# A change to a kernel

A Trainium2 kernel in Tile. Each change is traced through the code before it is run; then its result is given, and at the end why.

## The inputs

From the reference program:

~~~python
D_MODEL = 2048
BATCH = 1
SEQ = 512
DEPTH = 2
DEC_BATCH = 8
DEC_SEQ = 8
PAST_LEN = 2048
PAGE_SIZE = 128
HEAD_DIM = 128
MEM_HEADS = 4
MEM_WIDTH = MEM_HEADS * HEAD_DIM
N_MEM = 256
MIX_WIDTH = D_MODEL - MEM_WIDTH
N_A_LAYERS = DEPTH // 2
N_B_LAYERS = DEPTH - N_A_LAYERS
CONV_CH = MIX_WIDTH
CONV_WIDTH = 31
B_GROUPS = ((128, 1), (512, 4), (2048, 16))
N_GROUPS = len(B_GROUPS)
B_HEADS_PER_GROUP = MIX_WIDTH // (N_GROUPS * HEAD_DIM)
B_HEADS = N_GROUPS * B_HEADS_PER_GROUP
B_OUT = B_HEADS_PER_GROUP * HEAD_DIM
REL_BUCKETS = 32
REL_MAX_DIST = max(w for w, _ in B_GROUPS)
Q_BLOCK = 128
LN_EPS = 1e-5
ALPHA = (2 * DEPTH) ** 0.25
BETA = (8 * DEPTH) ** -0.25
NEG_INF = -1e30
A_IN_WIDTH = 3 * CONV_CH + 2 * MEM_WIDTH
B_IN_WIDTH = B_HEADS * HEAD_DIM + B_OUT + 2 * MEM_WIDTH
kernel_name = 'yoco_conformer_dilated_attn_decoder_step'
_drawn_inputs = setup_inputs
def setup_inputs(seed: int = 0) -> dict:
    key = jax.random.key(seed)
    ks = iter(jax.random.split(key, 32))
    f32 = jnp.float32
    def nrm(shape, scale):
        return jax.random.normal(next(ks), shape, f32) * scale
    kv_scale = jnp.array([1.0, BETA], f32)
    inp = {}
    inp['x_prompt'] = nrm((BATCH, SEQ, D_MODEL), 1.0)
    inp['x_sample'] = nrm((DEC_BATCH, DEC_SEQ, D_MODEL), 1.0)
    inp['state_conv'] = nrm((N_A_LAYERS, DEC_BATCH, CONV_WIDTH - 1, CONV_CH), 0.5)
    for g, (w, _) in enumerate(B_GROUPS):
        inp['state_kv_g%d' % g] = nrm((DEC_BATCH, min(w, PAST_LEN), 2, B_HEADS_PER_GROUP, HEAD_DIM), 1.0) * kv_scale[None, None, :, None, None]
    inp['cache_mem_kv'] = nrm((DEPTH, DEC_BATCH, N_MEM, 2, MEM_HEADS, HEAD_DIM), 1.0) * kv_scale[None, None, None, :, None, None]
    inp['mem_prompt'] = nrm((BATCH, N_MEM, D_MODEL), 1.0)
    inp['a_w_in'] = nrm((N_A_LAYERS, D_MODEL, A_IN_WIDTH), D_MODEL ** -0.5)
    inp['a_w_dw'] = nrm((N_A_LAYERS, CONV_WIDTH, CONV_CH), CONV_WIDTH ** -0.5)
    inp['a_b_dw'] = nrm((N_A_LAYERS, CONV_CH), 0.01)
    inp['a_cn_g'] = 1.0 + nrm((N_A_LAYERS, CONV_CH), 0.01)
    inp['a_cn_b'] = nrm((N_A_LAYERS, CONV_CH), 0.01)
    inp['a_w_out'] = nrm((N_A_LAYERS, CONV_CH + MEM_WIDTH, D_MODEL), (CONV_CH + MEM_WIDTH) ** -0.5 * BETA)
    inp['b_w_in'] = nrm((N_B_LAYERS, D_MODEL, B_IN_WIDTH), D_MODEL ** -0.5)
    inp['b_w_out'] = nrm((N_B_LAYERS, B_OUT + MEM_WIDTH, D_MODEL), (B_OUT + MEM_WIDTH) ** -0.5 * BETA)
    inp['w_kv_shared'] = (nrm((D_MODEL, 2, B_HEADS * HEAD_DIM), D_MODEL ** -0.5) * kv_scale[None, :, None]).reshape(D_MODEL, 2 * B_HEADS * HEAD_DIM)
    inp['w_mem_kv'] = (nrm((DEPTH, D_MODEL, 2, MEM_WIDTH), D_MODEL ** -0.5) * kv_scale[None, None, :, None]).reshape(DEPTH, D_MODEL, 2 * MEM_WIDTH)
    inp['rel_bias'] = nrm((REL_BUCKETS, B_HEADS), 0.5)
    inp['ln_g'] = 1.0 + nrm((DEPTH, D_MODEL), 0.01)
    inp['ln_b'] = nrm((DEPTH, D_MODEL), 0.01)
    return inp
def setup_inputs(seed=0):
    import zlib
    import numpy as np
    out = dict(_drawn_inputs(seed))
    spreads = {}
    factors = {'cache_mem_kv': 5.265,
     'a_b_dw': 8.0,
     'a_cn_g': 8.0,
     'a_cn_b': 8.0,
     'b_w_in': 4.0,
     'b_w_out': 3.917,
     'rel_bias': 8.0,
     'ln_g': 3.924,
     'ln_b': 3.993}
    for name, (base, spread) in spreads.items():
        noise = np.random.default_rng([zlib.crc32(name.encode()), seed]).standard_normal(out[name].shape)
        drawn = base * np.exp(spread * noise) if base else spread * noise
        out[name] = jnp.asarray(drawn.astype(out[name].dtype))
    for name, factor in factors.items():
        out[name] = (out[name] * factor).astype(out[name].dtype)
    return out
~~~

## The kernel

This version passes the check below. Parts that the changes do not touch are left out, as marked.

~~~python
import math
from collections import deque
from contextlib import ExitStack
import numpy as np
import concourse.bass as bass
import concourse.tile as tile
from concourse import mybir
from concourse._compat import with_exitstack
F32 = mybir.dt.float32
F32R = mybir.dt.float32r
AF = mybir.ActivationFunctionType
OP = mybir.AluOpType
AX = mybir.AxisListType
D = 2048
KT = 16
TP, TS = 512, 64
T = TP + TS
# ... lines 18 to 23 stand in the diff
ALPHA = 4 ** 0.25
EPS = 1e-5
SCALE = HD ** -0.5
NEG = -1e30
LOWEST = -3.0e38
# ... lines 29 to 31 left out
GW = (W0, W1, W2)
# ... lines 33 to 38 left out
def _onehots():
    def vec(js, d):
        js = np.asarray(js)
        row = np.where((js >= 0) & (js <= 128), _bucket(d * np.clip(js, 0, 128)), 32)
# ... lines 43 to 57 left out
def trunk(ctx, tc, xt, memt, wm, wa, wao, wb, wbo, cst, scv, kc, rest, mc, relb, oneh,
# ... lines 59 to 61 left out
    cpool = ctx.enter_context(tc.tile_pool(name="cpool", bufs=1))
# ... lines 63 to 65 left out
    psum = ctx.enter_context(tc.tile_pool(name="psum", bufs=1, space=bass.MemoryType.PSUM))
    names = [0]
    def u(shape, dt=F32, name="u"):
        names[0] += 1
        return U.tile(list(shape), dt, tag="u", name=f"{name}{names[0]}")
    def small(n, name="s"):
        names[0] += 1
        return spool.tile([128, n], F32, tag="s", padded_shape=[128, 8], name=f"{name}{names[0]}")
    def at(shape=(128, 512)):
        names[0] += 1
        return psum.tile(list(shape), F32, tag="at", bufs=4, name=f"at{names[0]}")
# ... lines 77 to 80 left out
    ident = consts[:, 0:128]
    dw = consts[:, 128:500]
    b_dw, cn_g, cn_b = (consts[:, 500 + 12 * i:512 + 12 * i] for i in range(3))
    lng = [consts[:, 536 + 16 * i:552 + 16 * i] for i in range(2)]
    lnb = [consts[:, 568 + 16 * i:584 + 16 * i] for i in range(2)]
    ones = cpool.tile([128, 128], F32, name="ones")
    nc.gpsimd.memset(ones, 1.0)
    eps = cpool.tile([128, 1], F32, name="eps")
# ... lines 89 to 91 left out
    for t_ in qe + pe:
        nc.gpsimd.memset(t_, 0.0)
    def diag(t_, lo=0, n=4):
# ... lines 95 to 97 left out
    class Unit:
        def __init__(self, slab, nk, hi, lo, chunks, evac, ready=None, keep=False, cost=0.3):
            self.slab, self.nk, self.hi, self.lo = slab, nk, hi, lo
            self.chunks, self.evac, self.ready, self.keep, self.cost = chunks, evac, ready, keep, cost
    steps, quarters, halves = [], [], []
    raws, splits = {}, {}
    state = dict(dma=0, hi=0, split=0, pos=0, avail=0.0, extra=0.0)
    lanes = [deque(), deque(), deque()]
    bg = deque()
    hooks = {}
    def add_quarters(*uns):
        hid = {}
        for un in uns:
# ... lines 111 to 118 left out
    def add_unit(*uns):
        add_quarters(*uns)
        n = uns[0].nk // 4
        for q in range(n):
            for un in uns:
                steps.append((un, q, range(len(un.chunks)), q == n - 1))
    def add_two(ua, ub):
        for un in (ua, ub):
# ... lines 127 to 133 left out
    def issue_dma(upto):
        while state["dma"] < min(upto, len(halves)):
            i = state["dma"]
            un, h = halves[i]
# ... lines 138 to 144 left out
    def issue_hi(upto):
        while state["hi"] < min(upto, len(quarters)):
            i = state["hi"]
            un, q, hidx = quarters[i]
            issue_dma(hidx + 1)
            r = raws[hidx][:, (q % 2) * 512:(q % 2) * 512 + 512]
            if un.keep:
                state["keep"] = state.get("keep", 0) + 1
                f_ = extra if state["keep"] <= 2 else u
# ... lines 154 to 160 left out
    def issue_split(upto):
        while state["split"] < min(upto, len(quarters)):
# ... lines 163 to 165 left out
            if lo is None:
                lo = wpool.tile([128, 512], F32R, tag="wl", bufs=4, name=f"wl{i}")
            nc.vector.tensor_tensor(lo, r, cast(hi), op=OP.subtract)
            splits[i] = (hi, lo)
            state["split"] += 1
            state["avail"] -= 0.6
    def stage_lanes():
        for ln in lanes:
            if ln:
                try:
                    state["avail"] -= next(ln[0]) or 0.0
# ... lines 177 to 183 stand in the diff
        for ln in (lanes if lane is None else [lanes[lane]]):
            while ln:
                for _ in ln.popleft():
                    pass
    def run_steps(upto=None):
        upto = len(steps) if upto is None else upto
        while state["pos"] < upto:
            i = state["pos"]
            un, q, cs, last = steps[i]
            if not hasattr(un, "ps"):
                names[0] += 1
                un.ps = psum.tile([128, 2, 512], F32, tag="pp", bufs=2, name=f"pp{names[0]}")
            qi = un.qi[q]
            issue_split(qi + 1)
            issue_dma(quarters[qi][2] + (6 if "s" in scopes else 2))
            hi, lo = splits[qi]
            for kk in range(4):
                k = q * 4 + kk
                if un.ready:
                    for c in cs:
                        un.ready(k, c)
                w = (hi[:, kk * 128:(kk + 1) * 128], lo[:, kk * 128:(kk + 1) * 128])
                for a, (wi, xs) in enumerate(((0, un.hi), (0, un.lo), (1, un.hi))):
                    for c in cs:
                        c0, n = un.chunks[c]
                        nc.tensor.matmul(un.ps[:, c, :n], w[wi], xs[k][:, c0:c0 + n],
                                         start=(k == 0 and a == 0), stop=(k == un.nk - 1 and a == 2))
            state["avail"] += sum(un.chunks[c][1] for c in cs) * 12 / 2400 + state["extra"]
            for f in hooks.pop(i, []):
                f()
            top = max(v.qi[w_] for v, w_, _, _ in steps[i:i + 4]) + 1
            issue_hi(top)
            issue_split(max(v.qi[w_] for v, w_, _, _ in steps[i:i + 3]) + 1)
            if i and steps[i - 1][3]:
# ... lines 218 to 224 stand in the diff
        un = steps[state["pos"] - 1][0]
        if un.evac:
            un.evac(un.ps)
            un.evac = None
            state["avail"] -= un.cost
    C576 = [(0, 288), (288, 288)]
    CPS = [(0, 256), (256, 320)]
    def cols(ps, n=288):
        return ps[:, :, 0:n]
    def two(t_, n=288):
# ... lines 235 to 242 left out
    def open_extra(first=True):
# ... lines 244 to 253 left out
    def chunk_load():
        while cstate["load"] < min(cstate["use"] + 2, cstate["limit"]):
            i = cstate["load"]
            src = chunk_list[i]
# ... lines 258 to 262 left out
    def chunk_next():
        chunk_load()
        i = cstate["use"]
        t_ = ctiles.pop(i)
        cstate["use"] += 1
        return t_
    for l_ in range(2):
        for p_ in range(2):
            for c in range(4):
                chunk_list.append(mc[l_, p_, c])
    for p_ in range(2):
        for c in list(range(1, 13)) + [0] + list(range(13, 26)):
            chunk_list.append(kc[p_, c])
    copies = [(o_rest[i], rest[i]) for i in range(32)] + [(o_kc[p_, c], kc[p_, c]) for p_ in range(2) for c in range(26)]
    def copy_some():
        if copies:
            nc.sync.dma_start(*copies.pop(0))
    def extra(shape, dt, name):
        names[0] += 1
        return kvp[0].tile(list(shape), dt, tag="x", name=f"{name}{names[0]}")
    def split_f32r(src, shape, name, other=False):
        hi = (extra if other else u)(shape, F32R, name + "h")
        lo = (extra if other else u)(shape, F32R, name + "l")
        nc.scalar.copy(hi, src)
        nc.vector.tensor_tensor(lo, src, cast(hi), op=OP.subtract)
        return hi, lo
# ... lines 289 to 306 left out
    def mem_kv_units(l, his, los, kt, vt, spill=None):
        def evac(e):
            def f(ps):
# ... lines 310 to 319 left out
                if spill is not None:
                    nc.gpsimd.dma_start(spill[e], t_)
                elif e >= 4:
                    if h % 2 == 0:
                        v = u([128, 2, 2, HD], name="mv")
                        vt[h], vt[h + 1] = v[:, 0], v[:, 1]
                    def tr():
                        values(t_, vt[h])
                        yield
# ... lines 329 to 336 stand in the diff
        for c in range(2):
            p = at()
            nc.tensor.matmul(p[:, :288], ones, s[:, c * 288:(c + 1) * 288], start=True, stop=True)
            ps.append(p)
        return ps
    def mem_prompt(q, kt, vt, h, sink):
        for half in range(2):
            lg = at()
# ... lines 345 to 347 left out
            nm, sm, rs = small(2), small(2), small(2)
            nc.vector.reduce_max(nm, lg.rearrange("p (a n) -> p a n", a=2), axis=AX.X, negate=True)
            P = u([128, 512], name="mp")
            for a in range(2):
                nc.scalar.activation(P[:, a * 256:(a + 1) * 256], lg[:, a * 256:(a + 1) * 256], AF.Exp,
                                     bias=nm[:, a:a + 1], accum_out=sm[:, a:a + 1])
# ... lines 354 to 381 left out
    def mem_sample(qs, pair, sink):
# ... lines 383 to 394 left out
        nm, sm, rs = small(1), small(1), small(1)
# ... lines 396 to 407 left out
        for kk in range(2):
            cv = chunk_next().rearrange("p (r d) -> p r d", d=HD)
# ... lines 410 to 421 left out
    def bias_task():
        rb = u([33, 12], name="rb")
        nc.gpsimd.memset(rb[32:33, :], NEG)
        nc.gpsimd.dma_start(rb[0:32, :], relb)
        oh = [u([33, w], name="oh") for w in GW]
        off = 0
        for g in range(3):
            nc.gpsimd.dma_start(oh[g], oneh[:, off:off + GW[g]])
            off += GW[g]
        mt = u([128, 512], name="mt")
        nc.gpsimd.memset(mt, NEG)
        md = tc.dram_tile([128, 512], F32, name="md")
        nc.gpsimd.dma_start(md, mt)
        for p_ in range(2):
            nc.gpsimd.dma_start(tl_[p_, :, 128:640], md)
            nc.gpsimd.dma_start(tl_[p_, :, 640:1152], md)
            nc.gpsimd.dma_start(tl_[p_, :, 1152:1664], md)
            nc.gpsimd.dma_start(tl_[p_, :, 1664:1856], md[:, 0:192])
        yield
        for h in range(4):
            sc = []
            for g in range(3):
                p = at()
                nc.tensor.matmul(p[:, :GW[g]], rb[:, g * 4 + h:g * 4 + h + 1].to_broadcast([33, 128]), oh[g],
                                 start=True, stop=True)
                t_ = u([128, GW[g]], name="bt")
                nc.scalar.copy(t_, p[:, :GW[g]])
                d_ = tc.dram_tile([128, GW[g]], F32, name=f"bd{h}{g}")
                nc.gpsimd.dma_start(d_, t_)
                sc.append(d_)
                yield
            R = 512
            for r in range(4):
                o = (h * 4 + r) * 128 * R
                nc.gpsimd.dma_start(dram(tp_, o, [[32 * R, 4], [R, 32], [1, 256]]),
                                    dram(sc[0], 127 + r * (W0 - 1), [[0, 4], [4 * (W0 - 1), 32], [1, 256]]))
                nc.gpsimd.dma_start(tp_[h, r, 0:32, 0:128], md[0:32, 0:128])
            for g, w in ((1, W1), (2, W2)):
                nc.gpsimd.dma_start(
                    dram(tp_, h * 4 * 128 * R + 128 * (g + 1), [[128 * R, 4], [R, 128], [1, 128]]),
                    dram(sc[g], 127, [[0, 4], [w - 1, 128], [1, 128]]))
            yield
            pr, h2 = divmod(h, 2)
# ... lines 465 to 479 left out
    xh, xl = [None] * KT, [None] * KT
# ... lines 481 to 485 left out
        xh[k], xl[k] = split_f32r(xraw.pop(k), [128, T], "x")
    kmem, vmem = [None] * 4, [None] * 4
    mem_kv_units(0, memh, meml, kmem, vmem)
    n_memkv = len(steps)
# ... lines 490 to 493 left out
    later, cst_ = {}, {}
    cps = cpool.tile([128, NCT, HIST], F32, name="cps")
# ... lines 496 to 502 left out
    def ev_ga(j):
        def f(ps):
            ep = u([128, HIST + TP], name="ep")
            es = u([128, 8, HIST + 8], name="es")
            nc.vector.memset(ep[:, 0:HIST], 0.0)
            nc.sync.dma_start(es, scv[j])
            g = sg.pop(j)
            nc.vector.tensor_tensor(ep[:, HIST:].rearrange("p (c n) -> p c n", c=2), cols(ps, 256),
                                    g[:, 0:TP].rearrange("p (c n) -> p c n", c=2), op=OP.mult)
            nc.vector.tensor_tensor(es[:, :, HIST:], ps[:, 1, 256:320].rearrange("p (b s) -> p b s", b=8),
                                    g[:, TP:].rearrange("p (b s) -> p b s", b=8), op=OP.mult)
# ... lines 514 to 538 stand in the diff
                for c in range(2):
                    nc.vector.tensor_scalar(cst_["shift"][:, c * 288:(c + 1) * 288], ps_[c][:, :288], 1.0 / 128, None,
                                            op0=OP.mult)
                nc.vector.tensor_tensor(cv, cv, cst_["shift"], op=OP.subtract)
            def square():
                cst_["sq"] = u([128, T], name="sq")
                nc.scalar.activation(cst_["sq"], cv, AF.Square)
                if j == 0:
                    cst_["s1"] = u([128, T], name="s1")
                    nc.vector.tensor_copy(cst_["s1"], cv)
                    cst_["s2"] = cst_.pop("sq")
                else:
                    nc.vector.tensor_tensor(cst_["s1"], cst_["s1"], cv, op=OP.add)
            def square2():
# ... lines 553 to 561 stand in the diff
    def ev_qm(h):
        def f(ps):
# ... lines 564 to 575 stand in the diff
            if outs[h] is None:
# ... lines 577 to 582 stand in the diff
            for h in range(4):
                yield from mem_prompt(q[h], kt[h], vt[h], h, sink)
        def t2():
# ... lines 586 to 633 stand in the diff
            nc.vector.tensor_tensor(z, z, cst_["mean"], op=OP.subtract)
            nc.vector.tensor_tensor(z, z, cst_["rstd"], op=OP.mult)
            nc.scalar.activation(z, z, AF.Silu, bias=cn_b[:, j:j + 1], scale=cn_g[:, j:j + 1])
        def gate():
            nc.vector.tensor_tensor(z, z, gt[j], op=OP.mult)
            f_ = extra if j in (6, 7, 8) else u
            cath[j] = f_([128, T], F32R, "cath")
            nc.scalar.copy(cath[j], z)
        def low():
            f_ = extra if j in (6, 7, 8) else u
# ... lines 644 to 662 stand in the diff
    def ev_out(e, xhs, xls, key):
        st = ln.setdefault(key, {})
        def f(ps):
            r = rr[e] = u([128, T], name="r")
            nc.vector.scalar_tensor_tensor(two(r), two(cast(xhs[e])), ALPHA, cols(ps), op0=OP.mult, op1=OP.add)
            nc.vector.scalar_tensor_tensor(r, cast(xls[e]), ALPHA, r, op0=OP.mult, op1=OP.add)
            if e == 0:
                ps_ = colsum(r)
                st["shift"] = u([128, T], name="shift")
                for c in range(2):
                    nc.vector.tensor_scalar(st["shift"][:, c * 288:(c + 1) * 288], ps_[c][:, :288], 1.0 / 128, None,
                                            op0=OP.mult)
            nc.vector.tensor_tensor(r, r, st["shift"], op=OP.subtract)
            sq = u([128, T], name="sq")
            nc.scalar.activation(sq, r, AF.Square)
            if e == 0:
                st["s1"] = u([128, T], name="s1")
# ... lines 680 to 696 stand in the diff
        def __init__(self, d, order):
            self.d, self.order = d, order
        def __getitem__(self, k):
            return self.d[self.order[k]]
# ... lines 701 to 708 stand in the diff
        hooks.setdefault(n_out - 20 + 2 * j, []).append(lambda j=j: ld_mem1(j))
        hooks.setdefault(n_out - 17 + 2 * j, []).append(lambda j=j: sp_mem1(j))
    kmem1, vmem1 = [None] * 4, [None] * 4
    spill = tc.dram_tile([8, 128, NMEM], F32, name="spill")
    mem_kv_units(1, memh1, meml1, kmem1, vmem1, spill)
    def fetch_mem():
# ... lines 715 to 724 left out
        for i in range(2):
# ... lines 726 to 729 left out
            yield
        mem_tasks(qmb, kmem1, vmem1, gmb, mob, 4)
    n_fill = len(steps)
    yh, yl = [None] * KT, [None] * KT
    ydone = set()
# ... lines 735 to 750 stand in the diff
    B_Q, B_GT, B_QM, B_GM, B_K, B_V = 0, 12, 16, 20, 24, 36
    q_, k_, v_ = {}, {}, {}
    qn, kn, vn = {}, {}, {}
    oo = [None] * 4
    def cls_view(t_):
        return t_.rearrange("p (r c i) -> p r c i", r=4, c=2)
    def ps_cls(ps):
        return cols(ps, 256).rearrange("p c (i r) -> p r c i", r=4)
    def ev_q(g, h):
        pr, h2 = divmod(h, 2)
# ... lines 761 to 768 left out
    def ev_kv(kind, g, h):
        pr, h2 = divmod(h, 2)
        def f(ps):
# ... lines 772 to 781 left out
            nc.gpsimd.dma_start(o_kv[kind, g, h], t_)
            if kind == 0:
                k_[g, h] = t_
            else:
                def tr():
                    yield
                    p = at()
                    for b in range(4):
                        nc.tensor.transpose(p[:, b * 128:(b + 1) * 128], t_[:, b * 128:(b + 1) * 128], ident)
# ... lines 791 to 797 stand in the diff
        def ldb(r):
            bias[r] = u([128, 512], name="pb")
            nc.sync.dma_start(bias[r], tp_[h, r])
        ldb(0)
        yield
        pt0 = [u([128, 4, 4, 32], name="pt0") for _ in range(2)]
        acc = None
        accv = None
        for r in range(4):
# ... lines 807 to 821 left out
            mx, nm, sm, rs = small(1), small(1), small(1), small(1)
# ... lines 823 to 848 left out
                                     pt0[half][:, a].rearrange("p r i -> p (r i)"),
                                     start=False, stop=(a == 3 and half == 1), skip_group_check=True)
        if oo[h] is None:
            oo[h] = u([128, T], name="oo")
        nc.scalar.copy(oo[h][:, 0:TP].rearrange("p (a i r) -> p a r i", a=4, r=4), accv)
# ... lines 854 to 859 stand in the diff
        nc.vector.tensor_copy(oo[h][:, t0:t0 + n], src)
    sres = {}
    def sample_keys(pr):
        L = [u([128, n], name="L") for n in (320, 512, 512, 512)]
        sres[pr] = L
        for i, (c0, n) in enumerate(((0, 320), (320, 512), (832, 512), (1344, 512))):
            nc.sync.dma_start(L[i], tl_[pr, :, c0:c0 + n])
        for g in range(3):
            nc.vector.tensor_copy(diag(qe[g]), qn[pr][:, g].rearrange("p h (a b s) -> p (h a) b s", a=2, b=4))
# ... lines 869 to 884 left out
    def sample_rest(pr):
# ... lines 886 to 901 left out
        nm, sm, rs = small(1), small(4), small(1)
# ... lines 903 to 923 left out
        for i in range(13):
            if i < 12:
                weights(i + 1)
            cv = chunk_next().rearrange("p (r d) -> p r d", d=HD)
# ... lines 928 to 938 left out
        for h2 in range(2):
            src = vn[pr][:, h2].rearrange("p g n -> p (g n)")
# ... lines 941 to 951 left out
        for rg in range(4):
            h2 = rg // 2
            nc.tensor.matmul(acc[32 * rg:32 * rg + 32, 0:128], nwt[0:64, 128 + rg * 32:128 + rg * 32 + 32],
                             nvt[0:64, 256 + h2 * 128:256 + (h2 + 1) * 128],
# ... lines 956 to 966 stand in the diff
            for lane, t_ in tasks:
                lanes[lane].append(t_)
        return g
    def mark(pr):
        vdone[pr] = True
        yield 0.0
    qmb, gmb, mob, gtb = [None] * 4, [None] * 4, [None] * 4, [None] * 4
    def ev_qmb(h):
        def f(ps):
# ... lines 976 to 981 left out
    def unit_b(row, ev, ch=CPS):
        return Unit(wb[row], KT, yh, yl, ch, ev, (lambda k, c: y_ready(k, c if ch is C576 else None)), cost=0.2)
# ... lines 984 to 988 left out
    for pr in range(2):
        hs = (2 * pr, 2 * pr + 1)
        for h in hs:
            for g in range(3):
                ev = ev_q(g, h)
                if h % 2 and g == 2:
                    ev = chain(ev, (1, every(2, sample_keys(pr))))
                add_unit(unit_b(B_Q + g * 4 + h, ev))
        for h in hs:
            for g in range(3):
                ev = ev_kv(0, g, h)
                if h % 2 and g == 2:
                    ev = chain(ev, (1, every(2 - pr, sample_rest(pr))))
                add_unit(unit_b(B_K + g * 4 + h, ev))
        for h in hs:
            for g in range(3):
                ev = ev_kv(1, g, h)
                if g == 2:
                    ev = chain(ev, (0, prompt_attn(h)))
                    if h % 2:
# ... lines 1009 to 1023 stand in the diff
    ld_mem(0)
    issue_dma(1)
    ld_mem(1)
    issue_dma(2)
    for j in range(2, 8):
        ld_mem(j)
    for q in range(4):
# ... lines 1031 to 1035 left out
    run_steps(n_memkv)
    scopes.pop("s")[0].close()
    open_kv()
    run_steps(n_mem - 8)
    chunk_load()
    run_steps(n_mem + 1)
# ... lines 1042 to 1048 stand in the diff
    run_steps(n_gate + 4)
    while bg:
        one_bg()
    nc.gpsimd.dma_start(o_cp, cps)
    run_steps(n_out)
    finish_evac()
    for k in range(KT):
        xh[k] = xl[k] = None
    cath.clear()
# ... lines 1058 to 1064 stand in the diff
            a_, b_ = ln_a(e, c)
            bg.append(a_)
            if prev:
                bg.append(prev)
            prev = b_
    bg.append(prev)
    state["extra"] = 0.3
    run_steps(n_fill + 16)
    while bg:
        one_bg()
    state["extra"] = 0.0
# ... lines 1076 to 1096 stand in the diff
    from concourse.bass_utils import run_bass_kernel_spmd as _run
    a = {k: np.asarray(v) for k, v in inputs.items()}
    f4 = np.float32
    def slabs(w):
        k, e = w.shape
        return np.ascontiguousarray(w.reshape(k // 128, 128, e // 128, 128).transpose(2, 1, 0, 3)).reshape(
            e // 128, 128, k)
    x = np.concatenate([a["x_prompt"].reshape(TP, D), a["x_sample"].reshape(TS, D)], 0)
    xt = np.ascontiguousarray(x.reshape(T, KT, 128).transpose(2, 1, 0))
    memt = np.ascontiguousarray(a["mem_prompt"].reshape(NMEM, KT, 128).transpose(2, 1, 0))
    wm = np.stack([slabs(a["w_mem_kv"][l]) for l in range(2)])
    wa = slabs(a["a_w_in"][0])
    wao = a["a_w_out"][0]
    wao = slabs(np.concatenate([wao[CH:], wao[:CH]], 0))
    wb = np.concatenate([slabs(a["b_w_in"][0]), slabs(a["w_kv_shared"])], 0)
    wbo = a["b_w_out"][0]
    wbo = slabs(np.concatenate([wbo[512:], wbo[:512]], 0))
    def chan(v, n):
        return np.ascontiguousarray(v.reshape(n, 128).T)
    dw = a["a_w_dw"][0].reshape(TAPS, NCT, 128).transpose(2, 1, 0).reshape(128, NCT * TAPS)
# ... lines 1117 to 1160 left out
    cs = r["o_cs"][..., 8:].transpose(2, 3, 0, 1).reshape(1, 8, HIST, CH)
# ... lines 1162 to 1170 left out
    ok = r["o_kc"]
# ... lines 1172 to 1177 left out
    s1 = np.empty((2, 2, 2, 2, 4, 128, 4, HD), f4)
    s1[:, 0] = ok[:, 1:5].reshape(2, 4, 128, 2, 2, 4, 128).transpose(0, 3, 4, 1, 6, 5, 2)
    s1[:, 1] = ok[:, 14:18].reshape(2, 4, 128, 2, 2, 4, HD).transpose(0, 3, 4, 5, 2, 1, 6)
    s2 = np.empty((2, 2, 2, 2, 4, 128, 8, HD), f4)
# ... lines 1182 to 1190 left out
    mem = r["o_mem"].reshape(2, 2, 4, 128, NMEM).transpose(0, 4, 1, 2, 3)[:, None]
    return (np.ascontiguousarray(y[:TP])[None], y[TP:].reshape(8, 8, D), cp, cs, g_p[0], g_s[0], g_p[1], g_s[1],
            g_p[2], g_s[2], np.ascontiguousarray(mem))
~~~

## The check

Each version is built for the chip and then run in the instruction-level simulator with its race detector on. The run must end, and the outputs must be finite and agree with the reference within bounds. A version can fail by a data race, a semaphore race, a deadlock, NaN or inf, wrong values, a read of memory that it has not written, or a refusal by the build. The simulator fills memory that was never written with NaN and refuses most reads of bytes that still belong to an earlier tile. Tile gives a tile its slot at its first write; tiles of one tag take their slots in the order in which the code first writes them, while other ready work may be reordered; a deadlock over slots is found when the kernel is built.

## Change 1, to the kernel above

~~~diff
--- before.py
+++ after.py
@@ -18,6 +18,8 @@
 NMEM = 256
 HD = 128
 CH = 1536
+ORDER = "p p qm p qm p qm qm p gm gm p gm gm mem p gt p gt gt p gt p gt gt p gt p gt"
+N_EARLY = ORDER.split().count("gt")
 NCT = CH // 128
 TAPS = 31
 HIST = TAPS - 1
@@ -177,7 +179,10 @@
                 except StopIteration:
                     ln.popleft()
     def one_bg():
-        c, f = bg.popleft()
+        it = bg.popleft()
+        while len(it) > 2 and not it[2]():
+            stage_lanes()
+        c, f = it[:2]
         f()
         state["avail"] -= c
     def drain(lane=None):
@@ -218,7 +223,7 @@
                 finish_evac()
             stage_lanes()
             state["avail"] = min(state["avail"], 4.0)
-            while bg and state["avail"] > 0:
+            while bg and state["avail"] > 0 and (len(bg[0]) < 3 or bg[0][2]()):
                 one_bg()
             state["pos"] += 1
     def finish_evac():
@@ -329,8 +334,10 @@
                     lanes[0].append(tr())
             return f
         us = [Unit(wm[l, e], KT, his, los, [(0, NMEM)], evac(e)) for e in range(8)]
-        add_unit(*us[:2])
-        for un in us[2:]:
+        n = 2 if spill is None else 0
+        if n:
+            add_unit(*us[:n])
+        for un in us[n:]:
             add_unit(un)
     def colsum(s):
         ps = []
@@ -514,25 +521,49 @@
             nc.gpsimd.dma_start(o_cs[j], es)
             nc.scalar.copy(cps[:, j, :], ep[:, TP:TP + HIST])
             cv = convs[j] = u([128, T], name="conv")
-            cs = cv[:, TP:].rearrange("p (b s) -> p b s", b=8)
+            cs = cv[:, TP:]
+            prod = {}
+            def sample_tap(k, bias=None):
+                g = min(k // 8, 3)
+                if g not in prod:
+                    prod[g] = u([128, 9, TS], name="prod")
+                dst = prod[g][:, k - 8 * g + (1 if g else 0), :].rearrange("p (b s) -> p b s", b=8)
+                w = dw[:, j * 31 + k:j * 31 + k + 1]
+                if bias is None:
+                    nc.scalar.activation(dst, es[:, :, k:k + 8], AF.Copy, scale=w)
+                else:
+                    nc.scalar.activation(dst, es[:, :, k:k + 8], AF.Identity, scale=w, bias=bias)
+            def sample_sum(g):
+                n = 9 if g in (1, 2) else 8
+                if g == 0 and j:
+                    nc.scalar.activation(prod[0][:, 8, :], cst_["shift"][:, TP:], AF.Copy, scale=-1.0)
+                    n = 9
+                dst = cs if g == 3 else None
+                if dst is None:
+                    prod[g + 1] = u([128, 9, TS], name="prod")
+                    dst = prod[g + 1][:, 0, :]
+                nc.vector.reduce_sum(dst, prod.pop(g)[:, 0:n, :].rearrange("p k n -> p n k"), axis=AX.X)
             def first():
                 w = dw[:, j * 31:j * 31 + 1]
+                b = b_dw[:, j:j + 1]
+                sample_tap(0, b)
                 if j == 0:
-                    nc.vector.tensor_scalar(cv[:, 0:TP], ep[:, 0:TP], w, b_dw[:, j:j + 1], op0=OP.mult, op1=OP.add)
-                    nc.vector.tensor_scalar(cs, es[:, :, 0:8], w, b_dw[:, j:j + 1], op0=OP.mult, op1=OP.add)
+                    nc.vector.tensor_scalar(cv[:, 0:TP], ep[:, 0:TP], w, b, op0=OP.mult, op1=OP.add)
                     return
-                nc.scalar.activation(cv, cst_["shift"], AF.Identity, bias=b_dw[:, j:j + 1], scale=-1.0)
+                nc.scalar.activation(cv[:, 0:TP], cst_["shift"][:, 0:TP], AF.Identity, bias=b, scale=-1.0)
                 nc.vector.scalar_tensor_tensor(cv[:, 0:TP], ep[:, 0:TP], w, cv[:, 0:TP], op0=OP.mult, op1=OP.add)
-                nc.vector.scalar_tensor_tensor(cs, es[:, :, 0:8], w, cs, op0=OP.mult, op1=OP.add)
             def tap(k):
                 w = dw[:, j * 31 + k:j * 31 + k + 1]
+                sample_tap(k)
                 nc.vector.scalar_tensor_tensor(cv[:, 0:TP], ep[:, k:k + TP], w, cv[:, 0:TP], op0=OP.mult, op1=OP.add)
-                nc.vector.scalar_tensor_tensor(cs, es[:, :, k:k + 8], w, cs, op0=OP.mult, op1=OP.add)
-            bg.append((0.6, first))
+            bg.append((0.67, first))
             if j - 1 in later:
                 bg.append(later.pop(j - 1))
             for k in range(1, TAPS):
-                bg.append((0.74, lambda k=k: tap(k)))
+                bg.append((0.67, lambda k=k: tap(k)))
+                if k in (9, 17, 25):
+                    bg.append((0.7, lambda g=k // 8 - 1: sample_sum(g)))
+            bg.append((0.7, lambda: sample_sum(3)))
             def shift():
                 ps_ = colsum(cv)
                 cst_["shift"] = u([128, T], name="shift")
@@ -553,9 +584,9 @@
                 nc.vector.tensor_tensor(cst_["s2"], cst_["s2"], cst_.pop("sq"), op=OP.add)
             if j == 0:
                 bg.append((1.3, shift))
-            bg.append((0.6, square))
+            bg.append((0.67, square))
             if j:
-                later[j] = (0.6, square2)
+                later[j] = (0.67, square2)
         return f
     qm, gm, mo = [None] * 4, [None] * 4, [None] * 4
     cath, catl = {}, {}
@@ -564,12 +595,10 @@
             t_ = qm[h] = u([128, T], name="qm")
             nc.scalar.activation(two(t_), cols(ps), AF.Copy, scale=SCALE)
         return f
-    def ev_gate(dst, h, after=None):
+    def ev_gate(dst, h):
         def f(ps):
             t_ = dst[h] = u([128, T], name="gt")
             nc.scalar.activation(two(t_), cols(ps), AF.Silu)
-            if after:
-                after(h)
         return f
     def m_sink(gates, outs, base):
         def f(h, t0, n, src):
@@ -577,6 +606,10 @@
                 outs[h] = u([128, T], name="mo")
             nc.vector.tensor_tensor(outs[h][:, t0:t0 + n], src, gates[h][:, t0:t0 + n], op=OP.mult)
         return f
+    def every(n, gen):
+        for _ in gen:
+            for _ in range(n):
+                yield
     def mem_tasks(q, kt, vt, gates, outs, base):
         sink = m_sink(gates, outs, base)
         def t1():
@@ -586,48 +619,68 @@
             for p_ in range(2):
                 yield from mem_sample([q[p_ * 2 + i][:, TP:T] for i in range(2)], p_, sink)
         lanes[0].append(t1())
-        lanes[1].append(t2())
+        lanes[1].append(every(2, t2()))
     def cat_split(outs, base):
         for h in range(len(outs)):
             cath[base + h], catl[base + h] = split_f32r(outs[h], [128, T], "cat")
             outs[h] = None
     hooks.setdefault(n_memkv + 2, []).append(lambda: lanes[2].append(bias_task()))
     GA, GB, GT, QM, GM = 0, 12, 24, 36, 40
+    order = ORDER.split()
+    count = dict(qm=0, gm=0, gt=0, p=0)
     seq = []
-    for j in range(NCT):
-        seq += [("gb", j), ("ga", j)]
-        if j == 2:
-            seq += [("qm", i) for i in range(4)]
-        if j == 3:
-            seq += [("gm", i) for i in range(4)]
-        if j == 3:
-            seq.append(None)
+    for it in order:
+        j = count.get(it)
+        if it == "p":
+            seq += [("gb", j), ("ga", j)]
+        else:
+            seq.append((it, j) if it in count else None)
+        if it in count:
+            count[it] += 1
+    gt = [None] * NCT
     for it in seq:
-        if it is None:
+        if it is None or it[0] == "mem":
             n_mem = len(steps)
             continue
         kind, j = it
         row, ev, ch = {"gb": (GB, ev_gb, CPS), "ga": (GA, ev_ga, CPS), "qm": (QM, ev_qm, C576),
-                       "gm": (GM, lambda h: ev_gate(gm, h), C576)}[kind]
-        add_unit(Unit(wa[row + j], KT, xh, xl, ch, ev(j)))
-    n_seq = len(steps)
-    gt = [None] * NCT
-    def rstd_of(st, n, f_=u):
-        p1 = colsum(st.pop("s1"))
-        p2 = colsum(st.pop("s2"))
-        m = st["mean"] = f_([128, T], F32, name="mean")
-        v = st["rstd"] = f_([128, T], F32, name="var")
-        for c in range(2):
-            s = slice(c * 288, (c + 1) * 288)
-            nc.vector.tensor_scalar(m[:, s], p1[c][:, :288], 1.0 / n, None, op0=OP.mult)
-            nc.scalar.activation(v[:, s], m[:, s], AF.Square)
-        for c in range(2):
-            s = slice(c * 288, (c + 1) * 288)
-            nc.vector.scalar_tensor_tensor(v[:, s], p2[c][:, :288], 1.0 / n, v[:, s], op0=OP.mult, op1=OP.subtract)
-            nc.scalar.activation(v[:, s], v[:, s], AF.Sqrt, bias=eps, scale=1.0)
-        for c in range(2):
-            s = slice(c * 288, (c + 1) * 288)
-            nc.vector.reciprocal(v[:, s], v[:, s])
+                       "gm": (GM, lambda h: ev_gate(gm, h), C576), "gt": (GT, lambda h: ev_gate(gt, h), C576)}[kind]
+        add_unit(Unit(wa[row + j], KT, xh, xl, ch, ev(j), cost=0.75 if kind == "ga" else 0.0))
+        if kind == "ga" and j == NCT - 1:
+            n_seq = len(steps)
+    def col_sums(t_, p, o):
+        for c in range(6):
+            nc.tensor.matmul(p[0:96, o + c:o + c + 1], t_[:, c * 96:(c + 1) * 96], ones[:, 0:1], start=True, stop=True)
+    def spread(src, dst):
+        for c in range(6):
+            nc.tensor.matmul(dst[c // 3][:, (c % 3) * 96:(c % 3) * 96 + 96],
+                             src[0:96, c:c + 1].to_broadcast([96, 128]), ident[0:96, 0:96], start=True, stop=True)
+    def deviation(p, n):
+        m, v = small(6), small(6)
+        nc.vector.tensor_scalar(m[0:96, 0:6], p[0:96, 0:6], 1.0 / n, None, op0=OP.mult)
+        nc.vector.tensor_tensor(v[0:96, 0:6], m[0:96, 0:6], m[0:96, 0:6], op=OP.mult)
+        nc.vector.scalar_tensor_tensor(v[0:96, 0:6], p[0:96, 6:12], 1.0 / n, v[0:96, 0:6], op0=OP.mult, op1=OP.subtract)
+        nc.scalar.activation(v[0:96, 0:6], v[0:96, 0:6], AF.Sqrt, bias=eps[0:96], scale=1.0)
+        nc.vector.reciprocal(v[0:96, 0:6], v[0:96, 0:6])
+        return m, v
+    def rstd_of(st, n):
+        p = at()
+        col_sums(st.pop("s1"), p, 0)
+        col_sums(st.pop("s2"), p, 6)
+        m, v = deviation(p, n)
+        yield 0.8
+        for key, src in (("mean", m), ("rstd", v)):
+            st[key] = [at()[:, 0:288] for _ in range(2)]
+            spread(src, st[key])
+    def conv_stats():
+        yield from rstd_of(cst_, CH)
+        for key in ("mean", "rstd"):
+            t_ = u([128, T], name="stat")
+            for c in range(2):
+                nc.scalar.copy(t_[:, c * 288:(c + 1) * 288], cst_[key][c])
+            cst_[key] = t_
+        cst_["ok"] = True
+        yield 0.0
     def conv_out(j):
         z = convs[j]
         def norm():
@@ -644,19 +697,15 @@
             catl[j] = f_([128, T], F32R, "catl")
             nc.vector.tensor_tensor(catl[j], z, cast(cath[j]), op=OP.subtract)
             convs[j] = gt[j] = None
-        return [(1.25, norm), (0.6, gate), (0.6, low)]
-    def after_gate(j):
-        st = pipe.setdefault(j, conv_out(j))
-        bg.append(st[0])
-        if j >= 1:
-            bg.append(pipe[j - 1][1])
-        if j >= 2:
-            bg.append(pipe[j - 2][2])
-        if j == NCT - 1:
-            bg.extend([pipe[j][1], pipe[j - 1][2], pipe[j][2]])
-    pipe = {}
-    for j in range(NCT):
-        add_unit(Unit(wa[GT + j], KT, xh, xl, C576, ev_gate(gt, j, after_gate)))
+        return [(1.25, norm, lambda: "ok" in cst_), (0.6, gate, lambda: gt[j] is not None), (0.6, low)]
+    def conv_outs():
+        pipe = [conv_out(j) for j in range(NCT)]
+        for j in range(NCT + 2):
+            for s_ in range(3):
+                if 0 <= j - s_ < NCT:
+                    bg.append(pipe[j - s_][s_])
+    for j in range(N_EARLY, NCT):
+        add_unit(Unit(wa[GT + j], KT, xh, xl, C576, ev_gate(gt, j)))
     n_gate = len(steps)
     rr = [None] * KT
     ln = {}
@@ -680,17 +729,72 @@
                 nc.vector.tensor_copy(st["s1"], r)
                 st["s2"] = sq
             else:
-                nc.vector.tensor_tensor(st["s1"], st["s1"], r, op=OP.add)
+                if key == "a" or e < KT - 1:
+                    nc.vector.tensor_tensor(st["s1"], st["s1"], r, op=OP.add)
                 nc.vector.tensor_tensor(st["s2"], st["s2"], sq, op=OP.add)
         return f
-    def ln_stats(key):
-        rstd_of(ln[key], D, extra if key == "a" else u)
-    def ln_apply(key, e, l, s):
-        st = ln[key]
-        r = rr[e]
-        nc.vector.tensor_tensor(r[:, s], r[:, s], st["mean"][:, s], op=OP.subtract)
-        nc.vector.tensor_tensor(r[:, s], r[:, s], st["rstd"][:, s], op=OP.mult)
-        nc.scalar.activation(r[:, s], r[:, s], AF.Identity, bias=lnb[l][:, e:e + 1], scale=lng[l][:, e:e + 1])
+    def ln_stats():
+        for _ in range(3):
+            yield 0.0
+        yield from rstd_of(ln["a"], D)
+        ln["a"]["ok"] = True
+        yield 0.0
+    def last_norm():
+        st = ln["b"]
+        halves = [slice(c * 288, (c + 1) * 288) for c in range(2)]
+        scaled = u([128, 128], name="scaled")
+        nc.scalar.activation(scaled, ones, AF.Copy, scale=-1.0 / D)
+        nm, rstd = u([128, T], name="mean"), u([128, T], name="var")
+        ps = []
+        p = at()
+        for s in halves:
+            ps.append(at()[:, 0:288])
+            nc.tensor.matmul(ps[-1], scaled, st["s1"][:, s], start=True, stop=False)
+            nc.tensor.matmul(ps[-1], scaled, rr[KT - 1][:, s], start=False, stop=True)
+        for c, s in enumerate(halves):
+            nc.scalar.copy(nm[:, s], ps[c])
+        nc.vector.tensor_tensor(st["s1"], st["s1"], rr[KT - 1], op=OP.add)
+        col_sums(st["s2"], p, 6)
+        col_sums(st["s1"], p, 0)
+        centred = {}
+        def centre(e):
+            nc.vector.tensor_tensor(rr[e], rr[e], nm, op=OP.add)
+            centred[e] = [rr[e]]
+        def centre_pe(e, t_):
+            for c, s in enumerate(halves):
+                nc.tensor.matmul(t_[c], ident, rr[e][:, s], start=True, stop=False)
+                nc.tensor.matmul(t_[c], ones[0:1, :], nm[0:1, s], start=False, stop=True)
+            centred[e] = t_
+        def pair():
+            t_ = psum.tile([128, 2, 512], F32, tag="pp", bufs=2, name="ppc")
+            return [t_[:, c, 0:288] for c in range(2)]
+        for e in range(3):
+            centre(e)
+        m, v = deviation(p, D)
+        for e in range(3, 8):
+            centre(e)
+        spread(v, ps)
+        centre_pe(8, pair())
+        for c, s in enumerate(halves):
+            nc.scalar.copy(rstd[:, s], ps[c])
+        centre_pe(9, pair())
+        for e in range(KT):
+            r = rr[e]
+            if e not in centred:
+                centre(e)
+            if len(centred[e]) == 1:
+                nc.vector.tensor_tensor(r, r, rstd, op=OP.mult)
+            else:
+                for c, s in enumerate(halves):
+                    nc.vector.tensor_tensor(r[:, s], centred[e][c], rstd[:, s], op=OP.mult)
+            nc.scalar.activation(r, r, AF.Identity, bias=lnb[1][:, e:e + 1], scale=lng[1][:, e:e + 1])
+            nc.sync.dma_start(o_y[e], r)
+    def ln_apply(e, c):
+        st = ln["a"]
+        r = rr[e][:, c * 288:(c + 1) * 288]
+        nc.vector.tensor_tensor(r, r, st["mean"][c], op=OP.subtract)
+        nc.vector.tensor_tensor(r, r, st["rstd"][c], op=OP.mult)
+        nc.scalar.activation(r, r, AF.Identity, bias=lnb[0][:, e:e + 1], scale=lng[0][:, e:e + 1])
         return r
     klist = [12, 13, 14, 15] + list(range(12))
     class Late:
@@ -701,8 +805,11 @@
     def cat_ready(k, c):
         while klist[k] not in catl:
             one_bg()
-    for e in range(KT):
-        add_unit(Unit(wao[e], KT, Late(cath, klist), Late(catl, klist), C576, ev_out(e, xh, xl, "a"), cat_ready, cost=3.3))
+    out_a = [Unit(wao[e], KT, Late(cath, klist), Late(catl, klist), C576, ev_out(e, xh, xl, "a"), cat_ready, cost=3.3)
+             for e in range(KT)]
+    add_unit(*out_a[:2])
+    for un in out_a[2:]:
+        add_unit(un)
     n_out = len(steps)
     ld_mem1, sp_mem1, memh1, meml1 = load_mem()
     for j in range(8):
@@ -735,16 +842,16 @@
     def ln_a(e, c):
         s = slice(c * 288, (c + 1) * 288)
         def norm():
-            r = ln_apply("a", e, 0, s)
+            r = ln_apply(e, c)
             if c == 0:
                 yh[e], yl[e] = u([128, T], F32R, "yh"), u([128, T], F32R, "yl")
-            nc.scalar.copy(yh[e][:, s], r[:, s])
+            nc.scalar.copy(yh[e][:, s], r)
         def low():
             nc.vector.tensor_tensor(yl[e][:, s], rr[e][:, s], cast(yh[e])[:, s], op=OP.subtract)
             ydone.add((e, c))
             if c == 1:
                 rr[e] = None
-        return (0.75, norm), (0.36, low)
+        return (0.75, norm, lambda: "ok" in ln["a"]), (0.36, low)
     def y_ready(k, c):
         while not (ydone >= ({(k, 0), (k, 1)} if c is None else {(k, c)})):
             one_bg()
@@ -791,7 +898,7 @@
                     v = v_[g, h] = u([128, 4, HD], name="vt")
                     nc.scalar.copy(v, p.rearrange("p (b d) -> p b d", b=4))
                     yield
-                lanes[0].append(tr())
+                lanes[2].append(tr())
         return f
     def prompt_attn(h):
         bias = {}
@@ -854,6 +961,7 @@
         yield
         for g in range(3):
             del q_[g, h], k_[g, h], v_[g, h]
+        pdone.add(h)
     def o_sink(h, t0, n, src):
         if oo[h] is None:
             oo[h] = u([128, T], name="oo")
@@ -956,11 +1064,17 @@
                              start=False, stop=True, tile_position=(0, 32 * rg), skip_group_check=True)
         yield from rows_out(acc, rs, o_sink, pr)
         del sres[pr], qn[pr], kn[pr], vn[pr]
+        sdone.add(pr)
     vdone = [False, False]
-    def every(n, gen):
-        for _ in gen:
-            for _ in range(n):
-                yield
+    pdone, sdone = set(), set()
+    def gate_o(h):
+        while not (h in pdone and h // 2 in sdone):
+            yield 0.0
+        nc.vector.tensor_tensor(oo[h], oo[h], gtb[h], op=OP.mult)
+        yield 0.7
+        cath[h], catl[h] = split_f32r(oo[h], [128, T], "cat")
+        oo[h] = gtb[h] = None
+        yield 0.7
     def chain(f, *tasks):
         def g(ps):
             f(ps)
@@ -1009,15 +1123,25 @@
                         ev = chain(ev, (2, mark(pr)))
                 add_unit(unit_b(B_V + g * 4 + h, ev))
     for h in range(4):
-        add_unit(unit_b(B_GT + h, ev_gate(gtb, h), C576))
+        add_unit(unit_b(B_GT + h, chain(ev_gate(gtb, h), (2, gate_o(h))), C576))
     n_b = len(steps)
     order_b = [4, 5, 6, 7, 0, 1, 2, 3]
-    for e in range(KT):
-        add_unit(Unit(wbo[e], 8, Late(cath, order_b), Late(catl, order_b), C576, ev_out(e, yh, yl, "b"), cost=3.3))
+    def o_ready(k, c):
+        while order_b[k] not in catl:
+            stage_lanes()
+    out_b = [Unit(wbo[e], 8, Late(cath, order_b), Late(catl, order_b), C576, ev_out(e, yh, yl, "b"), o_ready, cost=3.3)
+             for e in range(KT)]
+    add_unit(*out_b[:2])
+    for un in out_b[2:]:
+        add_unit(un)
     n_end = len(steps)
     def temp_pool():
         es_ = ExitStack()
         scopes["s"] = (es_, es_.enter_context(tc.tile_pool(name="spool2", bufs=4)))
+    def root_table():
+        nc.scalar.activation(small(1), eps, AF.Sqrt)
+    for i in (n_gate + 24, n_b + 8):
+        hooks.setdefault(i, []).append(root_table)
     for i in range(n_memkv, n_out, 3):
         hooks.setdefault(i, []).append(copy_some)
     temp_pool()
@@ -1042,7 +1166,8 @@
     mem_tasks(qm, kmem, vmem, gm, mo, NCT)
     run_steps(n_seq + 1)
     bg.append(later.pop(NCT - 1))
-    bg.append((3.0, lambda: rstd_of(cst_, CH)))
+    bg.append((0.0, lambda: lanes[0].append(conv_stats())))
+    conv_outs()
     drain()
     cat_split(mo, NCT)
     open_extra()
@@ -1058,7 +1183,7 @@
     catl.clear()
     close_extra()
     open_extra(False)
-    bg.append((3.0, lambda: ln_stats("a")))
+    lanes[0].append(ln_stats())
     prev = None
     for c in range(2):
         for e in range(KT):
@@ -1076,21 +1201,14 @@
     ln.pop("a")
     reopen_kv()
     chunk_load()
-    run_steps(n_b)
-    finish_evac()
+    run_steps(n_b - 8)
+    cat_split(mob, 4)
+    run_steps(n_end)
     while copies:
         copy_some()
     drain()
-    for h in range(4):
-        nc.vector.tensor_tensor(oo[h], oo[h], gtb[h], op=OP.mult)
-    cat_split(oo, 0)
-    cat_split(mob, 4)
-    run_steps(n_end)
     finish_evac()
-    ln_stats("b")
-    for e in range(KT):
-        r = ln_apply("b", e, 1, slice(0, T))
-        nc.sync.dma_start(o_y[e], r)
+    last_norm()
     scopes["kv"].close()
 def kernel(**inputs):
     import concourse.bacc as _bacc
~~~

### Trace

1. Hunks in order.
 - `ORDER`/`N_EARLY`: a layout string for the units of layer a.
 - `one_bg` and `run_steps`: background items may carry a third element, a readiness test.
 - `mem_kv_units`: pairing only when `spill is None`.
 - `ev_ga`: sample columns of the convolution move to ScalarE products in `prod` tiles (tag "u", `[128, 9, 64]`), summed by `reduce_sum` on VectorE.
 - `ev_gate`, `every`, `mem_tasks`: the callback goes, `every` moves up, the second lane is slowed.
 - Unit sequence: gates interleaved among pairs.
 - `rstd_of` and helpers `col_sums`, `spread`, `deviation`: statistics in `[96, 6]` form, PSUM tag "at".
 - `conv_out`/`conv_outs`: guarded pipeline.
 - `ev_out`, `ln_stats`, `last_norm`, `ln_apply`, `ln_a`: layer norms; `last_norm` uses "at" and "pp".
 - `tr()` to lane 2; `gate_o`, `pdone`, `sdone`, `o_ready`: output gating by tasks.
 - `root_table` hooks and the driver's order.

2. Counts in `ORDER`. Before `mem`: p 6, qm 4, gm 4. After it: p 6 and gt 1+2+1+2+1+1 = 8. So `NCT` = 12 pairs are emitted, `N_EARLY` = 8, and gates 8 to 11 follow in the later loop. The last word is gt, so `n_seq + 1` lies inside existing steps. The counts agree.

3. `prod` size. 9 × 64 × 4 = 2304 bytes per partition; a `[128, T]` tile is 576 × 4 = 2304 bytes. Tag "u" does not grow by this tile.

4. Slot indices in `sample_tap`: `g = min(k // 8, 3)`, slot `k - 8 * g + (1 if g else 0)`. Taps 0 to 7 use slots 0 to 7 of group 0; slot 8 is for minus shift when j > 0. Taps 8 to 15 use slots 1 to 8 of group 1; 16 to 23 the same of group 2; 24 to 30 slots 1 to 7 of group 3. Slot 0 of groups 1 to 3 is for the carried sum. `sample_sum` reads n = 8 (or 9) for group 0, 9 for groups 1 and 2, 8 for group 3. As an index scheme this covers every tap once.

5. Are the tiles behind those indices the same ones at write and at read? The queue order is `for k in range(1, TAPS)`: append `tap(k)`, and `if k in (9, 17, 25)` append `sample_sum(k // 8 - 1)`. `bg` is popped from the left, so for j = 0 the order is first, taps 1 to 9, `sample_sum(0)`, taps 10 to 17, `sample_sum(1)`, and so on.
 - `first`: `sample_tap(0, b)` creates `prod[0]`; taps 1 to 7 fill slots 1 to 7.
 - Tap 8: g = 1, `if g not in prod` holds, so `prod[1] = u(...)` is tile A; slot 1 of A is written.
 - Tap 9: g = 1 is in `prod`; slot 2 of A is written.
 - `sample_sum(0)`: n = 8, `dst` is None, and `prod[g + 1] = u([128, 9, TS], name="prod")` runs with no test. `prod[1]` now names a new tile B. The sum goes to B slot 0.
 - Taps 10 to 15: 1 is in `prod`, so slots 3 to 8 of B are written.

6. Does anything write B slots 1 and 2 afterwards? Taps 16 and 17 have g = 2. No other line names `prod[1]`. Tile A is no longer reachable. `sample_sum(1)` runs after tap 17 and executes `reduce_sum(dst, prod.pop(1)[:, 0:9, :]...)`, which reads B slots 0 to 8. Slots 1 and 2, bytes 256 to 767 per partition, were never written under B. They hold either NaN from the start or what an earlier "u" tile left there.

7. Is this confined to one group? Taps 16 and 17 create `prod[2]` first; `sample_sum(1)` replaces it, so `sample_sum(2)` again reads two unwritten slots. Taps 24 and 25 make `prod[3]`, replaced by `sample_sum(2)`, and `sample_sum(3)` reads 0 to 7 with 1 and 2 unwritten. It happens for every j from 0 to 11, on any schedule, because the Python order alone fixes it. The refill of tag "u" by Tile does not alter which bytes were written.

8. Operand legality of the new products. `nc.scalar.activation(dst, ..., AF.Copy, scale=w)` takes a `[128, 1]` pointer scale; the Trainium skill's ScalarE activation page allows scale as a per-partition pointer operand. The transposed view in `reduce_sum` keeps dim 0 as partitions, with a free-dimension reduction of stride 64 elements. These are not refusals on the printed lines.

9. `spread`: out[i, j] = sum over k of src[k] · ident[k, j] = src[j], 96 columns × 3 = 288 per tile; it agrees with `cols`. `col_sums` issues six start=True matmuls into columns of one bank; the PSUM page states that `first_mm` clears bits, not data, and none of these accumulates further, so the earlier columns survive.

10. Could the guarded `one_bg` spin for ever while building? `norm` waits on `"ok" in cst_`, set by `conv_stats`, which the preceding item appends to `lanes[0]`; `stage_lanes` advances it. `gate` waits on `gt[j]`. The first `out_a` steps, at q = 0, need only `klist` entries 12 to 15, filled by `cat_split(mo, NCT)`; the last gate's evacuation is due at step `n_gate`, before q = 1 asks for index 0. No spin is visible here.

11. `last_norm`: s1 for key "b" omits e = 15, and the matmul pair adds `rr[KT - 1]` with start=False into the same bank; the later `tensor_tensor` adds it to `st["s1"]` before `col_sums`. The sums agree. `gate_o` waits on `pdone` and `sdone`, both added at the end of their tasks.

12. Weighing. The certain fault is the replacement of `prod[g + 1]` in `sample_sum` after taps 8 and 9 (and 16, 17, 24, 25) have already made it. Its first effect is the `reduce_sum` of `sample_sum(1)` for j = 0, reading bytes of a tile that were never written, early in layer a. Lost products would also give wrong values, but the read comes first. The forecast is that the simulator refuses this read as one of unwritten or stale bytes.

Verdict before the run: it reads memory that it has not written, or goes out of bounds (chance of passing: 3 in 100).

### Result

The version read memory that it had not written, or went out of bounds.

~~~text
RuntimeError: Attempt to read data for sbuf tensor prod117_1278 (id: 225) accessed memory that's potentially conflicting with
  - memh13_133 (line 72, id: 33)
~~~

## Trying a fix

Steps 5 and 6 found it: `prod117_1278` is such a replacement `prod` tile, created by `sample_sum`, and its unwritten slots 1 and 2 still belong to `memh13_133`, an earlier tile made by the helper `u`. The carried sum must enter the tile that the taps already filled.

~~~diff
--- before.py
+++ after.py
@@ -541,5 +541,4 @@
                 dst = cs if g == 3 else None
                 if dst is None:
-                    prod[g + 1] = u([128, 9, TS], name="prod")
                     dst = prod[g + 1][:, 0, :]
                 nc.vector.reduce_sum(dst, prod.pop(g)[:, 0:n, :].rearrange("p k n -> p n k"), axis=AX.X)
~~~

Taps 8, 16 and 24 create groups 1, 2 and 3 before `sample_sum` of the preceding group runs, so the lookup finds a tile and every slot that is reduced has been written, for each of the three groups. In queue order at most two `prod` tiles are live, and fewer are made than before. The risk is a later fault that this early read hid, chiefly the PSUM tiles of tag `at` that `ln["a"]` holds across many items. Chance of passing: 87 in 100.

The patched version passed the check.

The run confirms that the patch cures the fault: every slot that is reduced is now written, and no part of the change is given up. The PSUM risk in the forecast did not show in this run. Keeping `prod[g + 1] = u(...)` under an `if g + 1 not in prod` test would serve as well; without it, `sample_sum` relies on the next group's first tap having run. The patched version was not run on a chip.

## Why change 1 failed

The rule that decides comes from the code: a group has one tile, made by whichever step touches it first, and a later step may only look it up. Before the change, each tap added its sample product in place into `cs`, so no tile could be lost between taps. A chip would be harmed too: by the code, six tap products per channel tile are dropped and stale bytes are added instead (not run).

The trace in hindsight. The forecast before the first run was right, and by the real cause. Step 5 decided it, by following which tile the name `prod[1]` held at tap 8, at `sample_sum(0)` and at tap 10, after step 4 had found the slot indices sound. The result settles the alternative left open in step 6: the bytes belonged to an earlier tile rather than being NaN from the start. The passing run of the patched version, which differs only in that allocation, agrees with steps 9 to 11 in finding no further fault there, though it tested none of them alone.

To carry over. When a partial-sum step shares a dictionary of tiles with steps that create entries on demand, replay the queue order and check that no step rebinds a key whose tile an earlier step has written and a later sum still has to read.
